# Moving the second half's differential-attention map combination from the Vector engine to accumulating matmuls on the Tensor engine

A Trainium2 kernel in raw Bass, reviewed for correctness before it was run.

## The reference

~~~python
import math
import jax, jax.numpy as jnp
from jax import lax
import numpy as np
D_MODEL = 1024
BATCH = 1
SEQ = 512
DEPTH = 1
CHUNK = 64
EPS = 1e-6
SSD_WIDTH = D_MODEL // 2
SSD_HEAD_DIM = 64
SSD_HEADS = SSD_WIDTH // SSD_HEAD_DIM
SSD_GROUPS = 2
SSD_HEADS_PER_GROUP = SSD_HEADS // SSD_GROUPS
SSD_STATE = 128
CONV_WIDTH = 4
SSD_CONV_CH = SSD_WIDTH + 2 * SSD_GROUPS * SSD_STATE
DIFF_WIDTH = D_MODEL - SSD_WIDTH
DIFF_HEADS = 4
DIFF_VDIM = DIFF_WIDTH // DIFF_HEADS
DIFF_QKDIM = DIFF_VDIM // 2
ROPE_DIM = DIFF_QKDIM // 4
ROPE_THETA = 500000.0
Q_BLOCK = 128
QK_COLS = DIFF_HEADS * 2 * DIFF_QKDIM
SPLITS = (SSD_WIDTH,
          SSD_WIDTH + SSD_CONV_CH,
          SSD_WIDTH + SSD_CONV_CH + SSD_HEADS,
          SSD_WIDTH + SSD_CONV_CH + SSD_HEADS + QK_COLS,
          SSD_WIDTH + SSD_CONV_CH + SSD_HEADS + 2 * QK_COLS)
IN_COLS = SPLITS[-1] + DIFF_WIDTH
MIX_WIDTH = SSD_WIDTH + DIFF_WIDTH
PEER_HEADS = 8
N_KEYS = 128
N_EXPERTS = N_KEYS * N_KEYS
PEER_KEY_DIM = 256
PEER_HALF = PEER_KEY_DIM // 2
PEER_TOPK = 16
PEER_TOKEN_BLOCK = 128
kernel_name = "hybrid_ssd_diffattn_peer_block"
def rmsnorm(x, w):
    xf = x.astype(jnp.float32)
    y = xf * lax.rsqrt(jnp.mean(xf * xf, axis=-1, keepdims=True) + EPS)
    return (y * w.astype(jnp.float32)).astype(x.dtype)
def rotary_tables(seq):
    inv = jnp.power(ROPE_THETA, -jnp.arange(0, ROPE_DIM, 2, dtype=jnp.float32) / ROPE_DIM)
    ang = jnp.arange(seq, dtype=jnp.float32)[:, None] * inv[None, :]
    return jnp.cos(ang), jnp.sin(ang)
def partial_rotary(x, cos, sin):
    half = ROPE_DIM // 2
    c = cos[:, None, None, :]
    s = sin[:, None, None, :]
    xf = x.astype(jnp.float32)
    x1, x2, xp = xf[..., :half], xf[..., half:ROPE_DIM], xf[..., ROPE_DIM:]
    out = jnp.concatenate([x1 * c - x2 * s, x1 * s + x2 * c, xp], axis=-1)
    return out.astype(x.dtype)
def causal_depthwise_conv(u, w, b):
    out = lax.conv_general_dilated(
        u, w[:, None, :].astype(u.dtype), window_strides=(1,),
        padding=[(CONV_WIDTH - 1, 0)],
        dimension_numbers=('NWC', 'WIO', 'NWC'),
        feature_group_count=u.shape[-1])
    return out + b.astype(u.dtype)
def ssd_branch(z, xbc, dt_raw, conv_w, conv_b, dt_bias, a_log, d_skip, norm_w):
    f32 = jnp.float32
    b, s, _ = z.shape
    nc = s // CHUNK
    G, HG = SSD_GROUPS, SSD_HEADS_PER_GROUP
    xbc = jax.nn.silu(causal_depthwise_conv(xbc, conv_w, conv_b))
    xs, bm, cm = jnp.split(xbc, [SSD_WIDTH, SSD_WIDTH + G * SSD_STATE], axis=-1)
    xs = xs.reshape(b, nc, CHUNK, G, HG, SSD_HEAD_DIM).astype(f32)
    bm = bm.reshape(b, nc, CHUNK, G, SSD_STATE).astype(f32)
    cm = cm.reshape(b, nc, CHUNK, G, SSD_STATE).astype(f32)
    dt = jax.nn.softplus(dt_raw.astype(f32) + dt_bias.astype(f32)).reshape(b, nc, CHUNK, G, HG)
    a = -jnp.exp(a_log.astype(f32)).reshape(G, HG)
    a_cs = jnp.cumsum(dt * a, axis=2)
    xdt = xs * dt[..., None]
    seg = a_cs[:, :, :, None] - a_cs[:, :, None, :]
    causal = jnp.tril(jnp.ones((CHUNK, CHUNK), dtype=bool))[:, :, None, None]
    decay = jnp.exp(jnp.where(causal, seg, -jnp.inf))
    cb = jnp.einsum('bclgn,bcsgn->bclsg', cm, bm)
    y_diag = jnp.einsum('bclsg,bclsgh,bcsghp->bclghp', cb, decay, xdt)
    decay_to_end = jnp.exp(a_cs[:, :, -1:] - a_cs)
    states = jnp.einsum('bclgn,bclgh,bclghp->bcghpn', bm, decay_to_end, xdt)
    chunk_decay = jnp.exp(a_cs[:, :, -1])
    def step(carry, inp):
        st, dc = inp
        return carry * dc[..., None, None] + st, carry
    init = jnp.zeros_like(states[:, 0])
    _, prev = lax.scan(step, init, (jnp.moveaxis(states, 1, 0), jnp.moveaxis(chunk_decay, 1, 0)))
    prev = jnp.moveaxis(prev, 0, 1)
    y_off = jnp.einsum('bclgn,bcghpn,bclgh->bclghp', cm, prev, jnp.exp(a_cs))
    y = y_diag + y_off + xs * d_skip.astype(f32).reshape(G, HG)[:, :, None]
    y = y.reshape(b, s, SSD_WIDTH)
    y = (y * jax.nn.silu(z.astype(f32))).reshape(b, s, G, SSD_WIDTH // G)
    y = y * lax.rsqrt(jnp.mean(y * y, axis=-1, keepdims=True) + EPS)
    y = y.reshape(b, s, SSD_WIDTH) * norm_w.astype(f32)
    return y.astype(z.dtype)
def diff_attention(q, k, v, qn_w, kn_w, lq1, lk1, lq2, lk2, subln_w, lambda_init, cos, sin):
    f32 = jnp.float32
    b, s, _ = q.shape
    nb = s // Q_BLOCK
    q = q.reshape(b, s, DIFF_HEADS, 2, DIFF_QKDIM)
    k = k.reshape(b, s, DIFF_HEADS, 2, DIFF_QKDIM)
    vf = v.reshape(b, s, DIFF_HEADS, DIFF_VDIM).astype(f32)
    q = partial_rotary(rmsnorm(q, qn_w), cos, sin).astype(f32)
    kf = partial_rotary(rmsnorm(k, kn_w), cos, sin).astype(f32)
    lam = (jnp.exp(jnp.sum(lq1.astype(f32) * lk1.astype(f32)))
           - jnp.exp(jnp.sum(lq2.astype(f32) * lk2.astype(f32))) + lambda_init)
    qb = jnp.moveaxis(q.reshape(b, nb, Q_BLOCK, DIFF_HEADS, 2, DIFF_QKDIM), 1, 0)
    k_chunk = jnp.arange(s) // CHUNK
    scale = DIFF_QKDIM ** -0.5
    def block(args):
        qi, i = args
        q_chunk = (i * Q_BLOCK + jnp.arange(Q_BLOCK)) // CHUNK
        mask = k_chunk[None, :] <= q_chunk[:, None]
        sc = jnp.einsum('bqhjd,bkhjd->bhjqk', qi, kf) * scale
        p = jax.nn.softmax(jnp.where(mask, sc, -jnp.inf), axis=-1)
        attn = p[:, :, 0] - lam * p[:, :, 1]
        return jnp.einsum('bhqk,bkhd->bqhd', attn, vf)
    o = lax.map(block, (qb, jnp.arange(nb)))
    o = jnp.moveaxis(o, 0, 1).reshape(b, s, DIFF_HEADS, DIFF_VDIM)
    o = rmsnorm(o, subln_w) * (1.0 - lambda_init)
    return o.reshape(b, s, DIFF_WIDTH).astype(v.dtype)
def peer_ffn(x, w_q, sub_keys, u, v):
    f32 = jnp.float32
    b, s, d = x.shape
    tb = PEER_TOKEN_BLOCK
    xt = x.reshape((b * s) // tb, tb, d)
    K = PEER_TOPK
    def block(xb):
        q = (xb @ w_q).reshape(tb, PEER_HEADS, 2, PEER_HALF).astype(f32)
        sc = jnp.einsum('thjd,hjnd->thjn', q, sub_keys.astype(f32))
        s_half, i_half = lax.top_k(sc, K)
        cand = (s_half[:, :, 0, :, None] + s_half[:, :, 1, None, :]).reshape(tb, PEER_HEADS, K * K)
        cand_idx = (i_half[:, :, 0, :, None] * N_KEYS + i_half[:, :, 1, None, :]).reshape(tb, PEER_HEADS, K * K)
        top_s, top_pos = lax.top_k(cand, K)
        idx = jnp.take_along_axis(cand_idx, top_pos, axis=-1)
        g = jax.nn.softmax(top_s, axis=-1)
        u_sel = u[idx]
        v_sel = v[idx]
        h = jax.nn.gelu(jnp.einsum('td,thkd->thk', xb, u_sel).astype(f32), approximate=False)
        return jnp.einsum('thk,thkd->td', (g * h).astype(xb.dtype), v_sel)
    out = lax.map(block, xt)
    return out.reshape(b, s, d).astype(x.dtype)
def setup_inputs(seed: int = 0) -> dict:
    key = jax.random.key(seed)
    ks = jax.random.split(key, 24)
    f32 = jnp.float32
    nrm = lambda k, shape, sc: jax.random.normal(k, shape, f32) * sc
    L = DEPTH
    dt0 = jnp.exp(jax.random.uniform(ks[5], (L, SSD_HEADS), f32) * (math.log(0.1) - math.log(0.001)) + math.log(0.001))
    return {
        'x': nrm(ks[0], (BATCH, SEQ, D_MODEL), 1.0),
        'mix_norm_w': 1.0 + nrm(ks[1], (L, D_MODEL), 0.05),
        'w_in': nrm(ks[2], (L, D_MODEL, IN_COLS), D_MODEL ** -0.5),
        'conv_w': nrm(ks[3], (L, CONV_WIDTH, SSD_CONV_CH), CONV_WIDTH ** -0.5),
        'conv_b': nrm(ks[4], (L, SSD_CONV_CH), 0.02),
        'dt_bias': dt0 + jnp.log(-jnp.expm1(-dt0)),
        'a_log': jnp.log(jax.random.uniform(ks[6], (L, SSD_HEADS), f32, 1.0, 16.0)),
        'd_skip': 1.0 + nrm(ks[7], (L, SSD_HEADS), 0.1),
        'ssd_norm_w': 1.0 + nrm(ks[8], (L, SSD_WIDTH), 0.05),
        'q_norm_w': 1.0 + nrm(ks[9], (L, DIFF_QKDIM), 0.05),
        'k_norm_w': 1.0 + nrm(ks[10], (L, DIFF_QKDIM), 0.05),
        'lambda_q1': nrm(ks[11], (L, DIFF_QKDIM), 0.1),
        'lambda_k1': nrm(ks[12], (L, DIFF_QKDIM), 0.1),
        'lambda_q2': nrm(ks[13], (L, DIFF_QKDIM), 0.1),
        'lambda_k2': nrm(ks[14], (L, DIFF_QKDIM), 0.1),
        'subln_w': 1.0 + nrm(ks[15], (L, DIFF_VDIM), 0.05),
        'w_out': nrm(ks[16], (L, MIX_WIDTH, D_MODEL), MIX_WIDTH ** -0.5),
        'ffn_norm_w': 1.0 + nrm(ks[17], (L, D_MODEL), 0.05),
        'peer_w_q': nrm(ks[18], (L, D_MODEL, PEER_HEADS * PEER_KEY_DIM), D_MODEL ** -0.5),
        'peer_sub_keys': nrm(ks[19], (L, PEER_HEADS, 2, N_KEYS, PEER_HALF), PEER_HALF ** -0.5),
        'peer_u': nrm(ks[20], (L, N_EXPERTS, D_MODEL), D_MODEL ** -0.5),
        'peer_v': nrm(ks[21], (L, N_EXPERTS, D_MODEL), 0.5),
    }
def reference(x, mix_norm_w, w_in, conv_w, conv_b, dt_bias, a_log, d_skip, ssd_norm_w,
              q_norm_w, k_norm_w, lambda_q1, lambda_k1, lambda_q2, lambda_k2, subln_w,
              w_out, ffn_norm_w, peer_w_q, peer_sub_keys, peer_u, peer_v):
    cos, sin = rotary_tables(x.shape[1])
    for layer in range(DEPTH):
        lambda_init = 0.8 - 0.6 * math.exp(-0.3 * layer)
        hn = rmsnorm(x, mix_norm_w[layer])
        proj = hn @ w_in[layer]
        z, xbc, dt_raw, q, k, v = jnp.split(proj, SPLITS, axis=-1)
        y_ssd = ssd_branch(z, xbc, dt_raw, conv_w[layer], conv_b[layer], dt_bias[layer],
                           a_log[layer], d_skip[layer], ssd_norm_w[layer])
        y_diff = diff_attention(q, k, v, q_norm_w[layer], k_norm_w[layer], lambda_q1[layer],
                                lambda_k1[layer], lambda_q2[layer], lambda_k2[layer],
                                subln_w[layer], lambda_init, cos, sin)
        x = x + jnp.concatenate([y_ssd, y_diff], axis=-1) @ w_out[layer]
        x = x + peer_ffn(rmsnorm(x, ffn_norm_w[layer]), peer_w_q[layer], peer_sub_keys[layer],
                         peer_u[layer], peer_v[layer])
    return x
_drawn_inputs = setup_inputs
def setup_inputs(seed=0):
    import zlib
    import numpy as np
    out = dict(_drawn_inputs(seed))
    spreads = {}
    factors = {}
    for name, (base, spread) in spreads.items():
        noise = np.random.default_rng([zlib.crc32(name.encode()), seed]).standard_normal(out[name].shape)
        drawn = base * np.exp(spread * noise) if base else spread * noise
        out[name] = __import__('jax').numpy.asarray(drawn.astype(out[name].dtype))
    for name, factor in factors.items():
        out[name] = (out[name] * factor).astype(out[name].dtype)
    return out
~~~

## The kernel before

This version passed the check below.

Parts that the change does not touch are left out, as marked.

~~~python
import math
import numpy as np
import concourse.bass as bass
from concourse import mybir
from contextlib import ExitStack
F32 = mybir.dt.float32
I32 = mybir.dt.int32
U32 = mybir.dt.uint32
BF16 = mybir.dt.bfloat16
ALU = mybir.AluOpType
ACT = mybir.ActivationFunctionType
AXX = mybir.AxisListType.X
P = 128
SEQ, DM = 512, 1024
NB = SEQ // P
KC = DM // P
HALF = 512
SSDW, HD, NH, NG, NST = 512, 64, 8, 2, 128
HPG = NH // NG
STRIP = 32
CONVW, CONVC = 4, 1024
CB = CONVC // P
DH, QKD, VD = 4, 64, 128
RD = 8
EPS = 1e-6
LAMBDA_INIT = 0.8 - 0.6 * math.exp(-0.3 * 0)
PH, TOPK, NKEY, NEXP = 8, 16, 128, 128 * 128
NSLOT = PH * TOPK
NEG = -3.0e38
NHALFW = 4
RING = 5
LAG = 44
MORE = 8
LAST = RING + MORE
HB = NB // 2
HT = HB * P
UNIT = 2 * TOPK
NUNIT = HB * NSLOT // UNIT
NTOK = 4
NGRP = HT // NTOK
FIRSTJ = 64
EXTRA = 16
EPART = P // EXTRA
EROW = NSLOT // EPART
FEW = HT - EXTRA
FEWG = FEW // NTOK
LATE = 5
WARM = 12
ACT_FROM = 0, 0
COL_Z, COL_XBC, COL_DT, COL_Q, COL_K, COL_V = 0, 512, 1536, 1544, 2056, 2568
IN_TILES = (COL_XBC, COL_XBC + 512, COL_Z, COL_Q, COL_K, COL_V)
R_DTB, R_ALOG, R_D, R_QN, R_KN, R_L = 0, 8, 16, 24, 88, 152
NROW = R_L + 4 * 64
C_ID, C_IOTA, C_TRI, C_COS, C_SIN = 0, 128, 256, 384, 384 + NB * RD
NCONST = C_SIN + NB * RD
V_MIX, V_SSD, V_SUB, V_CW, V_CB = 0, 8, 12, 13, 13 + CB * CONVW
V_FIRST = V_CB + CB
V_FFN = V_FIRST + TOPK
V_SUM = V_FFN + KC
V_PART = V_SUM + NH
V_TOKEN = V_PART + EPART
NCOLP = V_TOKEN + EXTRA
COVER = (0, 2, 16), (2, 4, 8), (4, 8, 4), (8, 16, 2)
NCAND = sum((end - first) * n for first, end, n in COVER)
FIRST_OF = [sum((min(a, end) - first) * n for first, end, n in COVER if first < a) for a in range(TOPK)]
# ... lines 66 to 252 left out
def block_program(nc, x, x_t, w_in, w_dt, w_out, w_q, keys_t, u, u_t, v, rows, ffn_w, cols, consts, out, away, x_kept):
    ctx = ExitStack()
    with ctx:
        def sb(name, shape, dt=F32):
            return ctx.enter_context(nc.sbuf_tensor(name, shape, dt))
        def sem(name):
            return ctx.enter_context(nc.semaphore(name))
        X = sb("X", [P, NB, DM])
        Y = sb("Y", [P, NB, DM])
        T8 = sb("T8", [P, 2, KC, HT])
        BIG = sb("BIG", [P, NKEY * HT])
        place = [0]
        first_of = {}
        def part(n, name=None):
            if name:
                first_of[name] = place[0]
            place[0] += n
            return BIG[:, place[0] - n:place[0]]
        W = part(NHALFW * 4 * HALF).rearrange("p (a n) -> p a n", a=NHALFW)
        XBC = part(CB * (HT + CONVW - 1), "XBC").rearrange("p (c n) -> p c n", c=CB)
        ROWS = part(NROW)
        ONES = part(P)
        TRIC = part(NCONST - 2 * P)
        Q2F = part(2 * PH * HT)
        Q2 = Q2F.rearrange("p (a n) -> p a n", n=HT)
        XC = Q2F[:, 0:CB * HT].rearrange("p (c n) -> p c n", c=CB)
        Z = Q2F[:, CB * HT:CB * HT + 2 * HALF].rearrange("p (b n) -> p b n", b=2)
        Q = Q2F[:, CB * HT + 2 * HALF:].rearrange("p (b n) -> p b n", b=2)
        K = part(2 * HALF, "K").rearrange("p (b n) -> p b n", b=2)
        QT = part(DH * HT, "QT").rearrange("p (h n) -> p h n", h=DH)
        DABF = part(DM)
        DAB = DABF.rearrange("p (h n) -> p h n", n=P)
        FW = DABF
        SEGF = part(DM, "SEG")
        SEG = SEGF.rearrange("p (g n) -> p g n", g=NG)
        AT = SEGF[:, 0:SEQ]
        DTT = SEGF[:, 0:SEQ]
        PPF = part(4 * HALF, "PP")
        PP = PPF.rearrange("p (a j n) -> p a j n", a=2, j=2)
        XS, XDT, XDTE = PPF[:, 0:SSDW], PPF[:, SSDW:2 * SSDW], PPF[:, 2 * SSDW:3 * SSDW]
        BM = PPF[:, 3 * SSDW:3 * SSDW + NG * NST]
        CBM = PPF[:, 3 * SSDW + NG * NST:].rearrange("p (g n) -> p g n", g=NG)
        ST = part(SSDW, "ST")
        TMP = part(2 * HALF).rearrange("p (a n) -> p a n", a=2)
        FREEJ = -(-place[0] // HT)
        place[0] = FREEJ * HT
        SCA0 = part(4 * HALF).rearrange("p (a n) -> p a n", a=4)
        V = part(NB * HALF, "V").rearrange("p (b n) -> p b n", b=NB)
        KT = part(DH * SEQ).rearrange("p (h n) -> p h n", h=DH)
        SCA1 = part(4 * HALF).rearrange("p (a n) -> p a n", a=4)
        SC = [SCA0, SCA1, V, KT]
        SCR = BIG[:, place[0]:]
        SCRJ = place[0] // HT
        HBUF = BIG[:, :].rearrange("p (j t) -> p j t", t=HT)
        ISELS = SCR[:, 1152:1664].rearrange("p (b j k) -> p b j k", b=HB, j=2)
        CONST = sb("CONST", [P, 2 * P])
        COLS = sb("COLS", [P, NCOLP])
        IDENT = CONST[:, C_ID:C_ID + P]
        IOTA = CONST[:, C_IOTA:C_IOTA + NKEY]
        TRI = TRIC[:, 0:P]
        COS, SIN = TRIC[:, P:P + NB * RD], TRIC[:, P + NB * RD:P + 2 * NB * RD]
        SS = sb("SS", [P, 8 * NB])
        DT = sb("DT", [P, NB, NH])
        DTS = sb("DTS", [P, 6, NB * NH])
        DA = sb("DA", [P, NB, NH])
        ACS = sb("ACS", [P, NB, 2 * NH])
        EACS = sb("EACS", [P, NB, NH])
        DTE = sb("DTE", [P, NB, NH])
        CD = sb("CD", [P, NB, NH])
        AH = sb("AH", [P, NH])
        LOOK = sb("LOOK", [P, 2, TOPK], BF16)
        OF_PART, OF_TOKEN = COLS[:, V_PART:V_PART + EPART], COLS[:, V_TOKEN:V_TOKEN + EXTRA]
        EIDX = DA[:, :, :].rearrange("p b h -> p (b h)")[:, 0:EROW].bitcast(I32)
        EIDXF = CD[:, :, :].rearrange("p b h -> p (b h)")[:, 0:EROW]
        EH = DT[:, :, :].rearrange("p b h -> p (b h)")[:, 0:EROW]
        EHM = DTS[:, 0:4, :].rearrange("p m n -> p (m n)")
        EHT = ACS[:, :, :].rearrange("p b n -> p (b n)")[:, 0:EXTRA]
        EY = X[:, HB + 1, :]
        UV = sb("UV", [P, RING, DM])
        SMALL = sb("SMALL", [P, 64])
        MX = sb("MX", [P, 2, 2])
        NMX = sb("NMX", [P, 2, 2])
        SUMS = sb("SUMS", [P, DH * NB, 2])
        RS = sb("RS", [P, 3, DH])
        NSQ = sb("NSQ", [P, NB, NG + DH])
        LAM = sb("LAM", [P, 6])
        LT = TMP[:, 0, 0:QKD]
        DIAG = TMP[:, 0, 0:2 * P].rearrange("p (b n) -> p b n", n=P)
        XW = Y[:, 0:2, :].rearrange("p b (c n) -> p (b c) n", n=HT)
        NORM0 = TMP[:, 1, 0:HT]
        SQT = Q2F[:, 0:KC * HT].rearrange("p (c n) -> p c n", n=HT)
        WC = sb("WC", [P, 8])
        G = sb("G", [P, NB, NSLOT])
        IDX = sb("IDX", [P, HB, NSLOT], I32)
        H = sb("H", [P, 2, UNIT])
        HG = sb("HG", [P, 2, UNIT])
        KT3 = sb("KT3", [P, 4, HT])
        EALL, EOWN, ETOK = KT3[:, 0, P:2 * P], KT3[:, 1, P:2 * P], KT3[:, 2, P:2 * P]
        SQ = KT3[:, :, :].rearrange("p (b a) n -> p b (a n)", b=2)
        SC_BACK = T8[:, 1].rearrange("p c n -> p (c n)").rearrange("p (a n) -> p a n", a=4)
        def pick_space(kind):
            nh = 4 if kind == 2 else 2
            m, place = (KT3[:, :, :].rearrange("p a n -> p (a n)") if kind == 1 else SCR[:, 0:1152]), [0]
            def part(n):
                place[0] += n
                return m[:, place[0] - n:place[0]]
            table = KT3[:, :, :].rearrange("p a n -> p (a n)") if kind == 2 else part(HALF)
            cand = table[:, HALF - nh * NCAND:HALF] if kind == 1 else part(nh * NCAND)
            return (table.bitcast(BF16), cand.rearrange("p (h c) -> p h c", c=NCAND),
                    part(2 * nh * TOPK).rearrange("p (h j k) -> p h j k", j=2, k=TOPK),
                    part(64 * (kind < 2)).rearrange("p (j k) -> p j k", j=2),
                    part(nh * TOPK).rearrange("p (h k) -> p h k", k=TOPK),
                    part(nh * TOPK).bitcast(U32).rearrange("p (h k) -> p h k", k=TOPK),
                    part(2 * nh * TOPK).bitcast(U32).rearrange("p (h m) -> p h m", m=2 * TOPK),
                    part(5 * nh * TOPK).bitcast(U32).rearrange("p (j k) -> p j k", j=5),
                    part(nh * TOPK).bitcast(BF16).rearrange("p (h m) -> p h m", m=2 * TOPK),
                    part(nh * TOPK).bitcast(BF16).rearrange("p (j k) -> p j k", j=2))
        KEYS_A = Q2F[:, 0:PH * NKEY].rearrange("p (a n) -> p a n", n=NKEY)
        KEYS = Y[:, HB:NB, :].rearrange("p b (a n) -> p (b a) n", n=NKEY)
        ONEHOT = X[:, HB:NB, :].rearrange("p q (a i k) -> p q a i k", a=2, i=NTOK)
        STREAM = [T8[:, 0, 0:4, :].rearrange("p c n -> p (c n)"), T8[:, 0, 4:8, :].rearrange("p c n -> p (c n)"),
                  Y[:, HB, :], Y[:, HB + 1, :]]
        NS = len(STREAM)
        def u_place(j):
            return X[:, j, :] if j in (2, 3) else STREAM[j % NS]
        BANKS = ctx.enter_context(nc.psum_tensor("BANKS", [P, 8, HALF], F32))
        PS = [BANKS[:, i, :] for i in range(8)]
# ... lines 380 to 395 left out
        ut_full, ut_done = sem("ut_full"), sem("ut_done")
        sc_full, mx_ready, exp_done, at_ready, att_full, att_done, pv_full, o_sq = (sem(n) for n in (
            "sc_full", "mx_ready", "exp_done", "at_ready", "att_full", "att_done", "pv_full", "o_sq"))
        yrs_half, yrs_done = sem("yrs_half"), sem("yrs_done")
        res_full, res_free = sem("res_full"), sem("res_free")
# ... lines 401 to 418 left out
        ORDER = work_order()
        nth = lambda names: {s: i for i, s in enumerate(s for s in ORDER if s[0] in names)}
        JOB = {s: n for s, n in nth(("x", "dt", "acs", "z", "q", "k", "v", "qt")).items()}
        fills = [s for s in JOB if s[0] == "x" and s[1] >= CB]
        JOB = {s: n for n, s in enumerate(s for s in JOB if s not in fills)}
        NORMS, TURNS, ROOTS = nth(("N", "F")), nth(("T",)), nth(("q1", "k1", "N"))
        SQUARES, RES = nth(("qs", "ks")), nth(("R0", "R1"))
        ROWSEQ = nth(("ru", "rv", "eu"))
        token_of = lambda g: (EXTRA + NTOK * g) % HT
        UPPER_G = (P - EXTRA) // NTOK
# ... lines 429 to 436 left out
        WEIGHED = {j: n for n, j in enumerate(j for j in range(NKEY) if KW[j])}
        COPIED = {g: n for n, g in enumerate(g for g in range(NGRP) if JS[g] < NKEY)}
        kind_of = lambda n: 2 if n >= NUNIT else int(n >= LATE)
        CHOSEN = nth(("r",))
        EXPS = nth(("e",))
        YTH = nth(("y",))
        DENSE = {t: m for m, t in enumerate(t for t in ORDER if t[0] == "y" and t[1] >= NUNIT)}
        RAW = {n: m for m, n in enumerate(n for step, n in ORDER if step == "y" and ("e", n) in EXPS)}
        POS = {s: i for i, s in enumerate(ORDER)}
        rows_until = lambda step: sum(s[0] in ("ru", "rv", "eu") for s in ORDER[:POS[step]])
        FIRST_V = rows_until(("gm", NGRP - 1))
        def spaces():
            in_use = {"K": RING + 3, "ST": RING + 3, "QT": RING + 4, "SEG": RING + 5, "PP": RING + 5, "V": RING + 6}
            def opened(step, name, at, guard, end):
                first = RING + at // DM if name == "XBC" else rows_until(step) + in_use[name] + 1
                return first_of[name] + at, first, guard, end
# ... lines 453 to 463 left out
        SPACES = spaces()
        LAST_IN = {}
# ... lines 466 to 491 left out
        PLACES = ring_places()
        CLOSED = {}
# ... lines 494 to 529 left out
        WDT = K[:, 0, 0:KC * STRIP]
# ... lines 531 to 615 left out
        def _(pe):
# ... lines 617 to 668 left out
            def first_channels():
# ... lines 670 to 672 left out
                for k in range(WARM):
                    nc.tensor.matmul(PS[7][:, 0:P], ONES, ONES, start=True, stop=True)
                pe.wait_ge(w_first, 16)
                for c0, c1 in ((0, 3), (3, 4), (4, KC)):
# ... lines 677 to 688 left out
            def x_weights(n, cb, c):
                at = c * (HALF // 2) + cb % 2 * P
                return W[:, (n + cb % 4 // 2) % NHALFW, at:at + P]
            def channels(half, cb, n, bank, signal, halves=(), weights=None):
                src = T8[:, half]
                for c in range(KC):
# ... lines 695 to 710 left out
            def ssd_maps(b):
                tok = slice(b % 2 * P, (b % 2 + 1) * P)
                if b:
                    pe.wait_ge(y_free, 3 * b)
# ... lines 715 to 721 left out
                for i in range(4):
                    last = nc.tensor.transpose(PS[0][:, i * P:(i + 1) * P], XC[:, i, tok], IDENT)
                last.then_inc(ssd_in, 1)
                for g in range(NG):
                    nc.tensor.transpose(PS[1][:, g * P:(g + 1) * P], XC[:, 4 + g, tok], IDENT)
                for g in range(NG):
                    last = nc.tensor.matmul(PS[1][:, (2 + g) * P:(3 + g) * P], XC[:, 4 + g, tok],
                                            XC[:, 6 + g, tok], start=True, stop=True)
                last.then_inc(ssd_in, 1)
                pe.wait_ge(dab_ready, b + 1)
                for g in range(NG):
                    for h in range(HPG):
                        last = nc.tensor.matmul(PS[2 + g][:, h * P:(h + 1) * P], DAB[:, g * HPG + h, :], TRI,
                                                start=True, stop=True)
                    last.then_inc(seg_full, 1)
            def ssd_products(b):
                tok = slice(b % 2 * P, (b % 2 + 1) * P)
                pe.wait_ge(m_ready, b * NG + NG)
                pe.wait_ge(xdt_ready, 2 * b + 1)
                pe.wait_ge(ssd_in_free, 3 * b + 1)
                for h in range(NH):
                    last = nc.tensor.matmul(PS[0][:, h * HD:(h + 1) * HD],
                                            SEG[:, h // HPG, (h % HPG) * P:(h % HPG + 1) * P],
                                            XDT[:, h * HD:(h + 1) * HD], start=True, stop=True)
                last.then_inc(y_full, 1)
                pe.wait_ge(seg_ready, b * NG + NG)
                if b:
                    pe.wait_ge(st_ready, b)
                    for g in range(NG):
                        last = nc.tensor.matmul(PS[2][:, g * 256:(g + 1) * 256], XC[:, 6 + g, tok],
                                                ST[:, g * 256:(g + 1) * 256], start=True, stop=True)
                    last.then_inc(yoff_full, 1)
                if b == NB - 1:
                    return
                pe.wait_ge(ssd_in_free, 3 * b + 3)
                pe.wait_ge(xdt_ready, 2 * b + 2)
                for g in range(NG):
                    last = nc.tensor.matmul(PS[1][:, g * 256:(g + 1) * 256], BM[:, g * P:(g + 1) * P],
                                            XDTE[:, g * 256:(g + 1) * 256], start=True, stop=True)
                last.then_inc(st_full, 1)
            def scores(i):
                b, h = i // DH, i % DH
                if i % 8 == 0:
                    pe.wait_ge(proj_free, job[0])
                if i >= 2:
                    pe.wait_ge(exp_done, 2 * (i - 1))
                for j in range(2):
                    last = nc.tensor.matmul(PS[4 + 2 * (i % 2) + j][:, 0:P * (b + 1)],
                                            QT[j * QKD:(j + 1) * QKD, h, b % 2 * P:(b % 2 + 1) * P],
                                            KT[j * QKD:(j + 1) * QKD, h, 0:P * (b + 1)], start=True, stop=True)
                    last.then_inc(sc_full, 1)
            def transpose_map(i):
                pe.wait_ge(at_ready, i + 1)
                if i >= 1:
                    pe.wait_ge(att_done, i)
                for kb in range(i // DH + 1):
                    last = nc.tensor.transpose(PS[3][:, kb * P:(kb + 1) * P],
                                               PP[:, i % 2, 0, kb * P:(kb + 1) * P], IDENT)
                last.then_inc(att_full, 1)
            def values(i):
                b, h = i // DH, i % DH
                pe.wait_ge(att_done, i + 1)
                if i % 8 == 0:
                    pe.wait_ge(y_free, 6 * (i // 8 + 1))
                elif h == 0 and v_bank(b) == 2:
                    pe.wait_ge(y_ready, y_count(1, b - 1))
                elif h == 0:
                    bank_01(1, y_ready, y_count(1, b))
                for kb in range(b + 1):
                    last = nc.tensor.matmul(PS[v_bank(b)][:, h * P:(h + 1) * P], AT[:, kb * P:(kb + 1) * P],
                                            V[:, kb, h * P:(h + 1) * P], start=(kb == 0), stop=(kb == b))
                last.then_inc(pv_full, 1)
            wo_at = [0, 0]
            for step, i in ORDER:
                if step == "x":
                    half, cb = i // CB, i % CB
                    if i == 0:
                        n = first_channels()
                    elif cb % 4 == 0:
                        n = weights_in()
                    if i == 2:
                        pe.wait_ge(w_full[1], 16)
                    if half == 0 and cb >= 2:
                        channels(0, cb, n, next_bank(), proj_full,
                                 [(t_done, c + 1) for c in range(KC)] if cb == 2 else (), x_weights)
# ... lines 807 to 822 left out
                elif step == "dt":
                    pe.wait_ge(proj_free, drained("dt", 0))
                    bank = next_bank()
                    for b in range(NB):
                        last = nc.tensor.matmul(bank[:, b * NH:(b + 1) * NH], DTT[:, b * P:(b + 1) * P],
                                                COLS[:, V_SUM:V_SUM + NH], start=True, stop=True)
                    last.then_inc(proj_full, 1)
                elif step == "acs":
                    pe.wait_ge(da_ready, 1)
                    bank = next_bank()
                    for b in range(NB):
                        nc.tensor.matmul(bank[:, b * 16:b * 16 + NH], TRI, DA[:, b, :], start=True, stop=True)
                        last = nc.tensor.matmul(bank[:, b * 16 + NH:b * 16 + 16], ONES, DA[:, b, :],
                                                start=True, stop=True)
                    last.then_inc(proj_full, 1)
                elif step in ("z", "q", "k", "v"):
# ... lines 839 to 847 left out
                elif step == "qt":
                    half, src, b = i // 4, (Q, K)[(i // 2 + i // 4) % 2], i % 2
                    pe.wait_ge(qk_ready, i + 1)
                    bank = next_bank()
                    for h in range(DH):
                        last = nc.tensor.transpose(bank[:, h * P:(h + 1) * P], src[:, b, h * P:(h + 1) * P], IDENT)
                    last.then_inc(proj_full, 1)
                elif step == "A":
# ... lines 856 to 876 left out
                elif step == "K":
# ... lines 878 to 883 left out
                    for k in range(4):
                        hj = 4 * c + k
                        pe.wait_ge(q2_done, 2 * PH * half + hj + 1)
                        last = nc.tensor.matmul(bank[:, k * P:(k + 1) * P], Q2[:, q_at(half, hj), b * P:(b + 1) * P],
                                                KEYS[:, hj, :] if half or c < 2 else KEYS_A[:, hj - PH, :],
                                                start=True, stop=True)
                    last.then_inc(ks_full, 1)
                elif step == "gl":
# ... lines 892 to 912 left out
                elif step == "xi" and i == 1:
                    pe.wait_ge(xi_in, 2)
                    nc.tensor.matmul(PS[7][:, 0:P], ETOK, EALL, start=True, stop=True).then_inc(xi_full, 1)
                elif step == "eh" and i == 2:
                    pe.wait_ge(eh_in, 1)
                    nc.tensor.matmul(PS[7][:, 0:EXTRA], EHM, OF_TOKEN, start=True, stop=True).then_inc(eh_full, 1)
                elif step == "sel":
                    pe.wait_ge(sel_ready, i + 1)
# ... lines 921 to 973 left out
        def _(act):
# ... lines 975 to 990 left out
            job = [0]
            def drain_bank(dst, func=ACT.Copy, view=None, scale=1.0):
                j = job[0]
                job[0] += 1
# ... lines 995 to 997 left out
            for step, i in ORDER:
# ... lines 999 to 1015 left out
                elif step == "dt":
                    drain_bank(DT[:, :, :].rearrange("p b h -> p (b h)"), view=lambda t: t[:, 0:NB * NH])
                    act.wait_ge(dt_step, 1)
                    nc.scalar.activation(DTS[:, 1], DTS[:, 0], ACT.Exp, scale=-1.0).then_inc(dt_act, 1)
                    act.wait_ge(dt_step, 2)
                    nc.scalar.activation(DTS[:, 3], DTS[:, 2], ACT.Ln).then_inc(dt_act, 1)
                    nc.scalar.activation(AH[:, :], ROWS[:, R_ALOG:R_ALOG + NH], ACT.Exp).then_inc(dt_act, 1)
                    act.wait_ge(lam_step, 2)
# ... lines 1024 to 1086 left out
                elif step == "A" and i < 2 * DH or step == "E":
                    b = i // DH
                    act.wait_ge(mx_ready, i + 1)
                    if i >= 2:
                        act.wait_ge(att_full, i - 1)
                    for j in range(2):
                        nc.scalar.activation(PP[:, i % 2, j, 0:P * (b + 1)], PS[4 + 2 * (i % 2) + j][:, 0:P * (b + 1)],
                                             ACT.Exp, bias=NMX[:, i % 2, j:j + 1],
                                             accum_out=SUMS[:, i, j:j + 1]).then_inc(exp_done, 1)
                elif step == "B":
                    b = i // DH
                    act.wait_ge(att_full, i + 1)
                    if i:
                        act.wait_ge(pv_full, i)
                    nc.scalar.activation(AT[:, 0:P * (b + 1)], PS[3][:, 0:P * (b + 1)], ACT.Copy)\
                        .then_inc(att_done, 1)
                elif step == "nq":
                    act.wait_ge(pv_full, DH * (i + 1))
                    for h in range(DH):
                        nc.scalar.activation(TMP[:, 1, h * P:(h + 1) * P], PS[v_bank(i)][:, h * P:(h + 1) * P], ACT.Square,
# ... lines 1107 to 1166 left out
                elif step == "y":
                    _, _, _, _, _, POS, _, PAB, _, PLACE = pick_space(kind_of(i))
# ... lines 1169 to 1238 left out
        def _(dve):
# ... lines 1240 to 1261 left out
            link(tt(SQT[:, 0:4, :], SQT[:, 0:4, :], SQT[:, 4:8, :], ALU.add))
            tt(SQT[:, 0:2, :], SQT[:, 0:2, :], SQT[:, 2:4, :], ALU.add).then_inc(sq_v, 1)
            for half in range(2):
                if half == 0:
# ... lines 1266 to 1274 left out
                if half:
                    for b in range(2):
                        ts(DIAG[:, b, :], IDENT, SS[:, 2 + b:3 + b], None, ALU.mult).then_inc(diag_ready, 1)
                    dve.wait_ge(ld_t_second, 16)
                    dve.wait_ge(scale_full, 2)
# ... lines 1280 to 1295 left out
            link(tt(DT[:, :, :], DT[:, :, :], bc(ROWS[:, R_DTB:R_DTB + NH], 1, NB), ALU.add))
            stt(DTS[:, 0], dt, -1.0, dt, ALU.mult, ALU.max).then_inc(dt_step, 1)
            dve.wait_ge(dt_act, 1)
            ts(DTS[:, 2], DTS[:, 1], 1.0, None, ALU.add).then_inc(dt_step, 1)
            dve.wait_ge(dt_act, 2)
            link(ts(DTS[:, 4], DTS[:, 2], 1.0, None, ALU.is_equal))
# ... lines 1302 to 1307 left out
            dve.wait_ge(dt_act, 3)
            stt(DA[:, :, :], DT[:, :, :], -1.0, bc(AH[:, :], 1, NB), ALU.mult, ALU.mult).then_inc(da_ready, 1)
            for i in range(2):
                a = ROWS[:, R_L + 128 * i:R_L + 128 * i + QKD]
# ... lines 1312 to 1340 left out
            def norm_and_rotate(src, col, root, first, half):
                nw = ROWS[:, col:col + QKD]
                dve.wait_ge(yrs_done, root + 1)
                for b in range(2):
# ... lines 1345 to 1355 left out
                    tt(h3[:, :, 0:RD], t[0], t[1], ALU.subtract)
                    tt(h3[:, :, RD:2 * RD], t[2], t[3], ALU.add).then_inc(qk_ready, 1)
                    dve.wait_ge(qk_ready, first + b + 1)
            def ssd_steps(b):
# ... lines 1360 to 1379 left out
            def ssd_second(b):
                y = Y[:, b, 0:SSDW]
                link(tt(hd3(y), hd3(XS), bc(ROWS[:, R_D:R_D + NH], 2, HD), ALU.mult))
                dve.wait_ge(y_full, b + 1)
                tt(y, y, PS[0][:, :], ALU.add).then_inc(y_free, 1)
                dve.wait_ge(y_free, 3 * b + 1)
                if b:
                    dve.wait_ge(yoff_full, b)
                    link(tt(hd3(TMP[:, 0, :]), hd3(PS[2][:, :]), bc(EACS[:, b, :], 2, HD), ALU.mult))
                    tt(y, y, TMP[:, 0, :], ALU.add).then_inc(y_free, 1)
                else:
                    nc.vector.tensor_copy(TMP[:, 0, 0:2], TMP[:, 0, 2:4]).then_inc(y_free, 1)
                dve.wait_ge(y_free, 3 * b + 2)
            def ssd_third(b):
                if b < NB - 1:
# ... lines 1395 to 1397 left out
                    else:
                        link(tt(hd3(ST), hd3(ST), bc(CD[:, b, :], 2, HD), ALU.mult))
                        tt(ST, ST, PS[1][:, :], ALU.add).then_inc(st_ready, 1)
                    dve.wait_ge(st_ready, b + 1)
                y = Y[:, b, 0:SSDW]
# ... lines 1403 to 1427 left out
            def choose(part, b, h):
                n = b * (PH // 2) + h // 2
                _, _, TOPV, _, TOPS, _, TOPI, _, _, _ = pick_space(kind_of(n))
# ... lines 1431 to 1440 left out
            def choose_sums(part, b, h):
                n = b * (PH // 2) + h // 2
                _, CAND, TOPV, _, TOPS, POS, _, _, _, _ = pick_space(kind_of(n))
# ... lines 1444 to 1455 left out
            def choice_space(n):
                b, q = n // 4, n % 4
                TABLE, _, _, ISELU, TOPS, POS, TOPI, PAB, VAL, PLACE = pick_space(kind_of(n))
# ... lines 1459 to 1463 left out
            def rows_of_choice(n):
# ... lines 1465 to 1471 left out
                for m, (first, _, c) in enumerate(COVER[1:]):
                    last = ts(PAB[:, m, :], pos, FIRST_OF[first], c, ALU.is_lt, ALU.mult)
                link(last)
                tt(VAL[:, :, TOPK + 1:], TOPI[:, :, TOPK + 1:], TOPI[:, :, TOPK:2 * TOPK - 1], ALU.subtract)
                tt(PAB[:, 0, :], PAB[:, 0, :], PAB[:, 1, :], ALU.bitwise_or)
                link(ts(PAB[:, 2, :], PAB[:, 2, :], 1, None, ALU.bitwise_or))
                link(tt(PAB[:, 3, :], PAB[:, 0, :], PAB[:, 2, :], ALU.bitwise_or))
                tt(PAB[:, 4, :], pos, PAB[:, 3, :], ALU.bitwise_and).then_inc(place_found, 1)
            def columns_of_choice(n):
# ... lines 1481 to 1486 left out
                folded = table.rearrange("p k (j c) -> p k j c", c=TOPK)
                link(tt(folded[:, :, :, 0:TOPK // 2], folded[:, :, :, 0:TOPK // 2], folded[:, :, :, TOPK // 2:], ALU.add))
                last = nc.vector.reduce_sum(isel.rearrange("p j k -> p k j"), folded[:, :, :, 0:TOPK // 2], AXX)
                if b >= HB:
                    last.then_inc(dense_keys, 1)
                    dve.wait_ge(dense_keys, DENSE[("y", n)] + 1)
                else:
                    link(last)
                    stt(IDX[:, b, q * UNIT:(q + 1) * UNIT], isel[:, 1, :], float(NKEY), isel[:, 0, :],
                        ALU.mult, ALU.add).then_inc(idx_ready, 1)
            def softmax_of(g, n, at):
                g3 = g.rearrange("p (h k) -> p h k", k=TOPK)
                link(nc.vector.reduce_sum(SMALL[:, at:at + n], g3, AXX))
                link(nc.vector.reciprocal(SMALL[:, at:at + n], SMALL[:, at:at + n]))
                return tt(g3, g3, bc(SMALL[:, at:at + n], 2, TOPK), ALU.mult)
            def onehots(g):
                if g >= 2:
# ... lines 1504 to 1509 left out
                for k in range(ACT_FROM[g % 2]):
                    ts(ONEHOT[:, g % 2, 1, k, :], IOTA, KT3[:, 1, t0 + k:t0 + k + 1], KT3[:, 2, t0 + k:t0 + k + 1],
                       ALU.is_equal, ALU.mult)
                if g >= FEWG:
                    dve.wait_ge(eh_done, 1)
                    for t in range(t0, t0 + NTOK):
                        last = ts(ONEHOT[:, g % 2, 0, t - t0, :], IOTA, KT3[:, 0, t:t + 1], EHT[:, t:t + 1],
                                  ALU.is_equal, ALU.mult)
                    last.then_inc(oh_i, 1)
# ... lines 1519 to 1521 left out
            def extra_rows(first):
                if first:
                    nc.vector.tensor_copy(ETOK.rearrange("p (t h) -> p t h", h=EPART), bc(IDENT[:, 0:EXTRA], 2, EPART))\
                        .then_inc(xi_in, 1)
                    stt(EALL, ISELS[:, 0, 1, :], float(NKEY), ISELS[:, 0, 0, :], ALU.mult, ALU.add).then_inc(xi_in, 1)
                    return
                dve.wait_ge(xi_full, 1)
# ... lines 1529 to 1532 left out
            for step, i in ORDER:
                b = i // DH
                if step == "cv":
                    convolve(i)
# ... lines 1537 to 1550 left out
                    ssd_second(i)
                elif step == "S3":
                    ssd_third(i)
                elif step == "q1":
                    head_squares("q", i)
                elif step == "k1":
                    head_squares("k", i)
                elif step == "q2":
                    norm_and_rotate(Q, R_QN, ROOTS[("q1", i)], 6 * i, i)
                elif step == "k2":
                    norm_and_rotate(K, R_KN, ROOTS[("k1", i)], 2 + 2 * i, i)
                elif step == "A":
                    maps = BANKS[:, 4 + 2 * (i % 2):6 + 2 * (i % 2), :]
                    if i < 2 * DH:
                        dve.wait_ge(sc_full, 2 * i + 2)
                        link(nc.vector.memset(maps[0:64, :, b * P + 64:(b + 1) * P], NEG))
                    else:
                        dve.wait_ge(masked, i - 2 * DH + 1)
                    if i >= 2:
                        dve.wait_ge(exp_done, 2 * (i - 1))
                    nc.vector.reduce_max(NMX[:, i % 2, :], maps[:, :, 0:P * (b + 1)], AXX, negate=True).then_inc(mx_ready, 1)
                    dve.wait_ge(mx_ready, i + 1)
                elif step == "c":
                    n = P * (b + 1)
                    dve.wait_ge(exp_done, 2 * i + 2)
                    link(nc.vector.reciprocal(RS[:, 2, 0:1], SUMS[:, i, 1:2]))
                    link(stt(RS[:, 2, 0:1], SUMS[:, i, 0:1], LAM[:, 4:5], RS[:, 2, 0:1], ALU.mult, ALU.mult))
                    stt(PP[:, i % 2, 0, 0:n], PP[:, i % 2, 1, 0:n], RS[:, 2, 0:1], PP[:, i % 2, 0, 0:n],
                        ALU.mult, ALU.add).then_inc(at_ready, 1)
                    dve.wait_ge(at_ready, i + 1)
                elif step == "N":
                    dve.wait_ge(pv_full, DH * (i + 1))
                    link(nc.vector.reciprocal(RS[:, 0, :], SUMS[:, i * DH:(i + 1) * DH, 0]))
                    link(stt(RS[:, 1, :], RS[:, 0, :], 256.0 / VD, RS[:, 0, :], ALU.mult, ALU.mult))
                    dve.wait_ge(y_sq, NG * (i + 1))
                    dve.wait_ge(o_sq, DH * (i + 1))
                    link(tt(NSQ[:, i, NG:], NSQ[:, i, NG:], RS[:, 1, :], ALU.mult))
                    inverse_mean(NSQ[:, i, :], NSQ[:, i, :], 256).then_inc(yrs_half, 1)
                elif step == "n2":
                    dve.wait_ge(yrs_done, ROOTS[("N", i)] + 1)
                    link(tt(RS[:, 1, :], RS[:, 0, :], NSQ[:, i, NG:], ALU.mult))
                    tt(Y[:, i, SSDW:DM].rearrange("p (h d) -> p h d", d=VD),
                       PS[v_bank(i)][:, :].rearrange("p (h d) -> p h d", d=VD), bc(RS[:, 1, :], 2, VD),
                       ALU.mult).then_inc(y_ready, 1)
                    dve.wait_ge(y_ready, y_count(1, i))
                elif step == "T":
                    evacuate_transposes(i)
                elif step in ("R0", "R1"):
                    c0 = int(step[1])
                    dve.wait_ge(res_full, RES[(step, i)] + 1)
                    if i < HB:
                        dve.wait_ge(ld_x[i], 16)
                    xb = X[:, i, c0 * HALF:(c0 + 1) * HALF]
                    tt(xb, xb, PS[RES[(step, i)] % 2][:, :], ALU.add).then_inc(res_free, 1)
                elif step == "F":
                    dve.wait_ge(sq_done, 3 + i)
# ... lines 1607 to 1611 left out
                    for c, signal in enumerate((f_half, y_ready)):
                        part = slice(c * HALF, (c + 1) * HALF)
                        stt(Y[:, i, part], X[:, i, part], SS[:, i:i + 1], FW[:, part], ALU.mult, ALU.mult)\
                            .then_inc(signal, 1)
                elif step in ("r0", "r1", "r2", "r"):
# ... lines 1617 to 1632 left out
                elif step == "eu":
# ... lines 1634 to 1638 left out
                    dve.wait_ge(row_in[k], 16 * fill)
                    stt(row, row, 1.0, EY, ALU.mult, ALU.mult, accum_out=EH[:, i:i + 1]).then_inc(used, 1)
                elif step in ("ru", "rv"):
                    s, n = ROWSEQ[(step, i)], i // UNIT
# ... lines 1643 to 1645 left out
                    if step == "ru":
                        acc = H[:, n % 2, i % UNIT:i % UNIT + 1]
                        stt(row, row, 1.0, Y[:, n // 4, :], ALU.mult, ALU.mult, accum_out=acc).then_inc(used, 1)
                    else:
                        xb = X[:, n // 4, :]
                        if i:
                            dve.wait_ge(used, ROWSEQ[("rv", i - 1)] + 1)
                        stt(xb, row, HG[:, n % 2, i % UNIT:i % UNIT + 1], xb, ALU.mult, ALU.add).then_inc(used, 1)
                elif step == "H":
                    dve.wait_ge(used, ROWSEQ[("ru", (i + 1) * UNIT - 1)] + 1)
# ... lines 1656 to 1678 left out
                elif step == "fin":
                    dve.wait_ge(x_back, 16)
                    for n in range(2):
                        dve.wait_ge(acc_full, 2 * i + n + 1)
                        xb = X[:, HB + i, n * HALF:(n + 1) * HALF]
                        tt(xb, xb, PS[6 - 2 * i + n][:, :], ALU.add).then_inc(out_ready, 1)
        @block.gpsimd
        def _(pool):
            ROWS_IN_ORDER = list(ROWSEQ)
            def fetch(s):
# ... lines 1689 to 1700 left out
                pool.indirect_dma_start(row_place(s), None, v if kind == "rv" else u,
                                        bass.IndirectOffsetOnAxis(at, 0)).then_inc(row_in[k], 16)
            for s in range(len(ROWSEQ)):
                fetch(s)
def kernel(**inputs):
# ... lines 1706 to 1711 left out
    cols = np.concatenate([
# ... lines 1713 to 1715 left out
        vec("ffn_norm_w").reshape(KC, P).T, np.tile(np.eye(STRIP, NH, dtype=np.float32), (P // STRIP, 1)),
        np.tile(np.eye(EPART, dtype=np.float32), (EXTRA, 1)), np.repeat(np.eye(EXTRA, dtype=np.float32), EPART, axis=0)], axis=1)
# ... lines 1718 to 1740 left out
    args = [nc.dram_tensor(k, a.shape, F32, kind="ExternalInput").ap() for k, a in arrays.items()]
    args.append(nc.dram_tensor("out", (SEQ, DM), F32, kind="ExternalOutput").ap())
    args += [nc.dram_tensor(k, (P, n * HALF), F32, kind="Internal").ap() for k, n in (("away", 3), ("x_kept", 4))]
# ... lines 1744 to 1747 left out
~~~

## The change

For query blocks 2 and 3 (maps `i >= 2 * DH`), the weighted sum of the two softmax maps is folded into the transposition the Tensor engine already performs. The Vector engine only builds `SHARE`, a diagonal matrix of the per-query factor. The Tensor engine then accumulates `PP0^T @ I + PP1^T @ SHARE` in PSUM, which gives the transposed combined map directly. This replaces a pass over up to 512 columns on the busy Vector engine with one 128-column instruction, and `SHARE` uses the `DTS` storage left idle after the dt computation.

~~~diff
--- before.py
+++ after.py
@@ -336,8 +336,9 @@
         RS = sb("RS", [P, 3, DH])
         NSQ = sb("NSQ", [P, NB, NG + DH])
         LAM = sb("LAM", [P, 6])
         LT = TMP[:, 0, 0:QKD]
+        SHARE = DTS[:, 0:4, :].rearrange("p m n -> p (m n)")
         DIAG = TMP[:, 0, 0:2 * P].rearrange("p (b n) -> p b n", n=P)
         XW = Y[:, 0:2, :].rearrange("p b (c n) -> p (b c) n", n=HT)
         NORM0 = TMP[:, 1, 0:HT]
         SQT = Q2F[:, 0:KC * HT].rearrange("p (c n) -> p c n", n=HT)
@@ -774,10 +775,14 @@
                 pe.wait_ge(at_ready, i + 1)
                 if i >= 1:
                     pe.wait_ge(att_done, i)
                 for kb in range(i // DH + 1):
-                    last = nc.tensor.transpose(PS[3][:, kb * P:(kb + 1) * P],
-                                               PP[:, i % 2, 0, kb * P:(kb + 1) * P], IDENT)
+                    at = slice(kb * P, (kb + 1) * P)
+                    if i < 2 * DH:
+                        last = nc.tensor.transpose(PS[3][:, at], PP[:, i % 2, 0, at], IDENT)
+                    else:
+                        nc.tensor.matmul(PS[3][:, at], PP[:, i % 2, 0, at], IDENT, start=True, stop=False)
+                        last = nc.tensor.matmul(PS[3][:, at], PP[:, i % 2, 1, at], SHARE, start=False, stop=True)
                 last.then_inc(att_full, 1)
             def values(i):
                 b, h = i // DH, i % DH
                 pe.wait_ge(att_done, i + 1)
@@ -1574,10 +1579,15 @@
                     n = P * (b + 1)
                     dve.wait_ge(exp_done, 2 * i + 2)
                     link(nc.vector.reciprocal(RS[:, 2, 0:1], SUMS[:, i, 1:2]))
                     link(stt(RS[:, 2, 0:1], SUMS[:, i, 0:1], LAM[:, 4:5], RS[:, 2, 0:1], ALU.mult, ALU.mult))
-                    stt(PP[:, i % 2, 0, 0:n], PP[:, i % 2, 1, 0:n], RS[:, 2, 0:1], PP[:, i % 2, 0, 0:n],
-                        ALU.mult, ALU.add).then_inc(at_ready, 1)
+                    if i < 2 * DH:
+                        stt(PP[:, i % 2, 0, 0:n], PP[:, i % 2, 1, 0:n], RS[:, 2, 0:1], PP[:, i % 2, 0, 0:n],
+                            ALU.mult, ALU.add).then_inc(at_ready, 1)
+                    else:
+                        if i > 2 * DH:
+                            dve.wait_ge(att_full, i)
+                        ts(SHARE, IDENT, RS[:, 2, 0:1], None, ALU.mult).then_inc(at_ready, 1)
                     dve.wait_ge(at_ready, i + 1)
                 elif step == "N":
                     dve.wait_ge(pv_full, DH * (i + 1))
                     link(nc.vector.reciprocal(RS[:, 0, :], SUMS[:, i * DH:(i + 1) * DH, 0]))
~~~

## The check

The check is the build for the chip, then a run in the instruction-level simulator with its race detector on. The run must end, and the outputs must be finite and agree with the reference within bounds. The ways it can end:

A. it passes
B. a data race: two accesses to the same memory (SBUF, PSUM or DRAM) that nothing orders, a PSUM bank conflict among them
C. a semaphore race: a wait that different increments can meet, or an increment or clear that is not ordered with a wait and can change what the wait sees
D. deadlock or hang: instructions wait on each other for ever, whether the build finds the cycle, the simulator stops, or the run times out
E. NaN or inf turns up in an output or on the way
F. wrong values: finite, but they differ from the reference by more than the check allows
G. a read of memory that was never written or still holds another tile's data, or an access out of bounds
H. the build refuses the kernel: no space, an operand or instruction that the hardware rules do not allow, or a check of the builder such as low-precision accumulation
I. the chip stops the program with an error

## The review, before the run

**Algebra.** A matmul gives `lhsT.T @ rhs`. The first product yields `out[k,q] = PP0[q,k]`. The second adds `PP1[q,k] * share[q]`, because `SHARE` is `IDENT` scaled per partition by `RS[:, 2, 0:1]`, and partitions are queries. That is the transpose of the old `stt` result. The sign and `LAM[:, 4:5]` still enter through the unchanged `RS` lines.

**PSUM accumulation.** Each 128-column piece of `PS[3]` gets `start=True, stop=False` and then `start=False, stop=True` back to back. The next `kb` starts with `start=True`. By the Trainium skill's PSUM page this clears the written-bits of the whole bank but not its data. Pieces already finished keep their sums, and no two groups are open together. `last` is the closing matmul of the last `kb`, so `att_full` covers every read and write of the map.

**PP ordering.** ACT writes both maps and signals `exp_done`. The Vector engine waits `exp_done, 2 * i + 2` before its `ts` signals `at_ready`, and PE waits `at_ready, i + 1`. PE therefore sees both maps through the Vector engine. The buffer `PP[:, i % 2]` is rewritten by exp(i+2), which waits `att_full, i + 1`. That means map i has finished, including the new PE read of `PP1`.

**SHARE reuse.** There is one copy, written for i = 8..15. For i = 9 the wait is `att_full >= 9`. Maps 0..8 give nine increments, so map 8 has finished reading. For i = 15 the wait is 15, so map 14 has finished. For i = 8 there is no earlier `SHARE` reader.

**DTS aliasing.** `DTS[:, 0:4, :]` is 4 × 32 = 128 columns, so the shape is [128, 128]. ACT's shown uses of rows 0 to 3 are the Exp and Ln, both observed through `dt_act` waits long before attention. `EHM` is the same storage, but it belongs to the extra-token work, which follows routing of the upper half. Before that, step `N` for block 3 waits `pv_full` 16, which is after PE's last read of `SHARE`.

**Same-engine hazards.** The `RS[:, 2, 0:1]` product is wrapped in `link`, and `ts` reads it afterwards. `dve.wait_ge(at_ready, i + 1)` remains before the next rewrite of `RS`.

**Semaphores.** The shown increments give `at_ready` and `att_full` one per map from a single engine each, in order. The new Vector wait adds no producer.

**Build rules.** All operands are fp32 with 128 partitions and 128 free columns within one bank. `ts` with a [P,1] scalar is already used for `DIAG`, and the view matches `EHM`'s. No SBUF is added.

**Numerics.** The exps are at most about 1, the masked entries are 0, and the factor is a ratio of positive sums times lambda. The columns read by PE, `0:P * (b + 1)`, are exactly those ACT wrote. Only rounding changes.

**Least trusted place.** This is `dve.wait_ge(att_full, i)` in step `c`, because `work_order` is not shown. Map i-1 needs `at_ready >= i`, from the previous `c`. It also needs `att_done >= i - 1`, from ACT's B(i-2), which needs map i-2 and values(i-3). None of these needs c(i).

A cycle would require PE to sit before map(i-1) on a Vector step placed after c(i). The existing PP double buffer already forces map i-1 before exp(i+1), and the natural order places B(i-1) before c(i). The cycle is unlikely, though the shown lines do not exclude it.

A second unseen item is the ring guard that hands `PP` to gathers. PE already read `PP0` last, so a guard covering a whole `PP[:, a]` slab also covers `PP1`.

Chances: A 84, B 4, C 1, D 6, E 1, F 2, G 1, H 1, I 0.

Forecast: A

## The result

The version passed the check. It also gave the right result on a Trainium2 chip.

## An earlier try

An earlier version of this change failed with a data race:

~~~text
RaceCondition: Single-core race (core 0)
WRITE(BIG) without proper synchronization with prior op WRITE(BIG) that updates row_in8 to 16, but this WRITE only waited on row_in8 >= 0. The prior op is SDMA packets on SWDGE queue 0 (qPoolDynamic) engines 0,1,2,3,4,5,6,7,8,9,10,11,12,13,14,15 (#27 on engine 0).
Prior Instruction I-10537 :  PL DMACopy out=[dt.float32@BIG_set+21232:[[32768, 128], [1, 1024]]] in=[dt.float32@u_set:[[1024, 16384], [1, 1024]], dt.int32@IDX_set+27:[[256, 128], [1, 1]], R[Pool_last_index_10535]] queue=qPoolDynamic mode=Copy oob_is_err=True cce_op=AluOpType.bypass single_packet=False ant_dge_precooked=False  update:S[row_in8]+=16
Current Instruction I-7467 : DVE TensorScalarPtr wait:S[dve_seq]>=163 out=[dt.float32@BIG_set+21744:[[32768, 128], [1, 128]]] in=[dt.float32@CONST_set:[[256, 128], [1, 128]], dt.float32@RS_set+8:[[12, 128], [1, 1]]] op0=AluOpType.mult reverse0=False op1=AluOpType.bypass reverse1=False apply_transpose=False is_tensor_scalar_addr=False is_scalar_tensor_tensor=False is_tensor_tensor_scan=False negate_second_output=False  update:S[at_ready]++1
~~~

From that version to this one:

~~~diff
--- before.py
+++ after.py
@@ -331,19 +331,19 @@
         UV = sb("UV", [P, RING, DM])
         SMALL = sb("SMALL", [P, 64])
         MX = sb("MX", [P, 2, 2])
         NMX = sb("NMX", [P, 2, 2])
         SUMS = sb("SUMS", [P, DH * NB, 2])
         RS = sb("RS", [P, 3, DH])
         NSQ = sb("NSQ", [P, NB, NG + DH])
         LAM = sb("LAM", [P, 6])
         LT = TMP[:, 0, 0:QKD]
-        SHARE = TMP[:, 0, 0:P]
+        SHARE = DTS[:, 0:4, :].rearrange("p m n -> p (m n)")
         DIAG = TMP[:, 0, 0:2 * P].rearrange("p (b n) -> p b n", n=P)
         XW = Y[:, 0:2, :].rearrange("p b (c n) -> p (b c) n", n=HT)
         NORM0 = TMP[:, 1, 0:HT]
         SQT = Q2F[:, 0:KC * HT].rearrange("p (c n) -> p c n", n=HT)
         WC = sb("WC", [P, 8])
         G = sb("G", [P, NB, NSLOT])
         IDX = sb("IDX", [P, HB, NSLOT], I32)
         H = sb("H", [P, 2, UNIT])
         HG = sb("HG", [P, 2, UNIT])
~~~

## Which parts matter

Each of these was run through the same check:

- the change without its part at lines 778 to 779 (from `last = nc.tensor.transpose(PS[3][:, kb * P:(kb + 1) * P],`) of the kernel before: gave wrong values ("output 0 (1, 512, 1024): relative error 8.192e-02 (under 2e-2 is asked for); farthest at (0, 304, 804): -0.43031156063079834 for 0.36525100469589233")
- the change without its part at lines 1578 to 1579 (from `stt(PP[:, i % 2, 0, 0:n], PP[:, i % 2, 1, 0:n], RS[:, 2, 0:1], PP[:, i`) of the kernel before: gave wrong values ("output 0 (1, 512, 1024): relative error 2.964e-01 (under 2e-2 is asked for); farthest at (0, 338, 712): 0.9128250479698181 for -1.916538119316101")

## Why

The product is right because the PE reads the same two maps that the Vector engine used to add. `nc.tensor.matmul(PS[3][:, at], PP[:, i % 2, 0, at], IDENT, start=True, stop=False)` writes PP0 transposed. The next line adds PP1 transposed, with each query column scaled by the diagonal of `SHARE`.

The two runs with a part left out show that both sides are needed.
- With the old transposition kept, PP1 of maps 8 to 15 no longer reaches `PS[3]`. The relative error is 8.192e-02, worst at token 304.
- With the old `stt` kept, `SHARE` is never built. The PE adds PP1 against whatever `DTS` holds from the dt work. The error is 2.964e-01, worst at token 338.

Both tokens lie in query block 2 (256 to 383), which the change covers.

**Where SHARE lives.** The earlier try decides this point. It had `SHARE = TMP[:, 0, 0:P]`. Adding up the `part(...)` sizes puts PP at column 19184 of `BIG`, `ST` at 21232 and `TMP` at 21744. The gather in the report writes 1024 columns from 21232, which is all of `ST` and all of `TMP[:, 0]`. The `TensorScalarPtr` writes 128 columns from 21744, inside that range, and it had waited on `row_in8` for nothing. The ring of gathered rows had already been given that place, and the new use extended the life of `TMP[:, 0]` into it.

The passing version uses `DTS[:, 0:4, :]`. `DTS` is its own tensor, outside `BIG`, and 4 × 32 gives the 128 columns.

**Sharing DTS.** The earlier uses shown are the dt steps, where the Vector engine waits on `dt_act` up to 3 before attention. The later use shown is `EHM`. PE issues map 15's matmuls before `values(15)`, so any Vector step after the block 3 `dve.wait_ge(pv_full, DH * (i + 1))` follows the last read of `SHARE`. That the `EHM` writer comes after this wait is not in the printed lines; the clean race check shows it is ordered.

**One copy of SHARE.** Map 9 may overwrite it only after map 8 has been read. `dve.wait_ge(att_full, i)` asks for 9, which is maps 0 to 8. For map 15 no older wait printed gives the same: exp(15) on ACT waits `att_full, i - 1`, which is 14 and stops at map 13. Without the new wait, the `ts` for map 15 could write under PE's read. Not run.

The wait also cannot close a loop in the order used. In trip i = 9 the waiter is Vector step c(9) and the holder is PE's map 8. Map 8 needs `at_ready` 9, which c(8) raised earlier in Vector order. The run ended, so the order in the unprinted list has no cycle.

**PSUM groups.** Each column piece opens and closes its pair before the next `start=True`. That start clears the written-bits of the bank, not its data, so finished pieces stand. Had all first products been issued before all second ones, on the chip every piece but the last would have been overwritten by its PP1 term. Not run.

**PP reuse.** PP1's last reader moved from the Vector engine to the PE. Within attention, exp(i+2) waits `att_full` for map i, whose increment sits on the final matmul. For gathers into PP the guards are not printed, and the clean run vouches for them.

The evidence gives no measure of speed, and no margin for the error of the passing version.

## On a chip

The version also gave the right result on a Trainium2 chip, so the identity matmul in place of the transpose was good enough there; nothing shown gives its error or rules out rare timing. The written-bits left by an earlier kernel do not matter to these groups, because each opens with `start=True`. That rests on the code and on the Trainium skill's page on the PSUM buffer.

## The review in hindsight

The forecast was right. The deciding steps were the count at `dve.wait_ge(att_full, i)` (nine increments for i = 9), the pairwise opening and closing of PSUM groups, and the lifetime of `DTS` between the dt steps and `EHM`.

There is one real gap. The review weighed the ring of gathers only for PP. It never said that `SHARE` lies outside the places in `BIG` that the ring is given, because `DTS` is a separate `sb(...)` tensor, and that was the point on which the earlier try failed. The review also left unsaid why the `att_full` wait is needed: ACT's own wait before exp(15) stops at map 13.

## What to carry to other kernels

When a change puts a new scratch value into old storage, list every user of those bytes by address, including DMA targets that reach them through another name. A scratch area that is idle for compute may already be promised to gathers, as `TMP[:, 0]` was here. When an operand gets a new reader on another engine, count that the one copy is released before it is written again. In PSUM, finish one accumulation pair before the next `start=True` in the same bank and 32-partition quadrant.
